# A change to a kernel

A Trainium2 kernel in raw Bass. Each change is traced through the code before it is run; then its result is given, and at the end why.

## The inputs

From the reference program:

~~~python
D_MODEL = 1024
BATCH = 1
SEQ = 1024
DEPTH = 2
DEC_BATCH = 8
DEC_SEQ = 4
PAST_LEN = 512
PAGE_SIZE = 128
N_MIXERS = 2
N_A_LAYERS = (DEPTH + 1) // 2
N_B_LAYERS = DEPTH // 2
N_HEADS = 8
HEAD_DIM = D_MODEL // N_HEADS
N_KV_HEADS = 2
GROUP = N_HEADS // N_KV_HEADS
IDX_HEADS = 8
IDX_DIM = 64
TOPK_MAX = 256
Q_BLOCK = 128
POOL_WINDOWS = (2, 4, 8, 16)
N_POOL_GROUPS = len(POOL_WINDOWS)
POOL_GROUP_DIM = D_MODEL // N_POOL_GROUPS
POOL_STATE = max(POOL_WINDOWS) - 1
D_FF = 4 * D_MODEL
RMS_EPS = 1e-6
Q_W = N_HEADS * HEAD_DIM
KV_W = N_KV_HEADS * HEAD_DIM
QI_W = IDX_HEADS * IDX_DIM
PROJ_SPLITS = (Q_W, Q_W + KV_W, Q_W + 2 * KV_W, Q_W + 2 * KV_W + QI_W, Q_W + 2 * KV_W + QI_W + IDX_DIM)
D_PROJ = Q_W + 2 * KV_W + QI_W + IDX_DIM + IDX_HEADS
kernel_name = 'dsa_pool_hybrid_step'
_drawn_inputs = setup_inputs
def setup_inputs(seed: int = 0) -> dict:
    key = jax.random.key(seed)
    ks = jax.random.split(key, 24)
    f32 = jnp.float32
    n_pages = PAST_LEN // PAGE_SIZE
    n_used = DEC_BATCH * n_pages
    n_pool = n_used + n_used // 4
    def nrm(k, shape, s):
        return jax.random.normal(k, shape, f32) * s
    page_table = jax.random.permutation(ks[6], n_pool)[:n_used].reshape(DEC_BATCH, n_pages).astype(jnp.int32)
    return {
        'x_prompt': nrm(ks[0], (BATCH, SEQ, D_MODEL), 1.0),
        'x_sample': nrm(ks[1], (DEC_BATCH, DEC_SEQ, D_MODEL), 1.0),
        'cache_k': nrm(ks[2], (N_A_LAYERS, n_pool, PAGE_SIZE, N_KV_HEADS, HEAD_DIM), 1.0),
        'cache_v': nrm(ks[3], (N_A_LAYERS, n_pool, PAGE_SIZE, N_KV_HEADS, HEAD_DIM), 1.0),
        'cache_kidx': nrm(ks[4], (N_A_LAYERS, n_pool, PAGE_SIZE, IDX_DIM), 1.0),
        'state_pool': nrm(ks[5], (N_B_LAYERS, DEC_BATCH, POOL_STATE, D_MODEL), 1.0),
        'page_table': page_table,
        'c_prompt': nrm(ks[7], (BATCH, D_MODEL), 1.0),
        'c_sample': nrm(ks[8], (DEC_BATCH, D_MODEL), 1.0),
        'norm_mix_g': 1.0 + nrm(ks[9], (DEPTH, D_MODEL), 0.05),
        'norm_ffn_g': 1.0 + nrm(ks[10], (DEPTH, D_MODEL), 0.05),
        'w_mod': nrm(ks[11], (DEPTH, D_MODEL, 6 * D_MODEL), 0.5 * D_MODEL ** -0.5),
        'b_mod': nrm(ks[12], (DEPTH, 6 * D_MODEL), 0.02),
        'dsa_w_in': nrm(ks[13], (N_A_LAYERS, D_MODEL, D_PROJ), D_MODEL ** -0.5),
        'dsa_w_o': nrm(ks[14], (N_A_LAYERS, N_HEADS * HEAD_DIM, D_MODEL), (N_HEADS * HEAD_DIM) ** -0.5),
        'pool_w': nrm(ks[15], (N_B_LAYERS, N_POOL_GROUPS, POOL_GROUP_DIM, POOL_GROUP_DIM), POOL_GROUP_DIM ** -0.5),
        'pool_scale': 1.0 + nrm(ks[16], (N_B_LAYERS, D_MODEL), 0.1),
        'w_up': nrm(ks[17], (DEPTH, D_MODEL, D_FF), D_MODEL ** -0.5),
        'w_down': nrm(ks[18], (DEPTH, D_FF, D_MODEL), D_FF ** -0.5),
        'final_norm_g': 1.0 + nrm(ks[19], (D_MODEL,), 0.05),
    }
def setup_inputs(seed=0):
    import zlib
    import numpy as np
    out = dict(_drawn_inputs(seed))
    spreads = {}
    factors = {}
    for name, (base, spread) in spreads.items():
        noise = np.random.default_rng([zlib.crc32(name.encode()), seed]).standard_normal(out[name].shape)
        drawn = base * np.exp(spread * noise) if base else spread * noise
        out[name] = __import__('jax').numpy.asarray(drawn.astype(out[name].dtype))
    for name, factor in factors.items():
        out[name] = (out[name] * factor).astype(out[name].dtype)
    return out
~~~

## The kernel

This version passes the check below. Parts that the changes do not touch are left out, as marked.

~~~python
from contextlib import ExitStack
import numpy as np
import concourse.bass as bass
from concourse import mybir
ALU = mybir.AluOpType
ACT = mybir.ActivationFunctionType
F32 = mybir.dt.float32
F32R = mybir.dt.float32r
I32 = mybir.dt.int32
D = 1024
SEQ = 1024
NB = 8
DT = 4
# ... lines 14 to 16 left out
HEADS = 8
# ... lines 18 to 22 left out
TOPK = 256
PS = 15
QW, KW, IW = HEADS * HD, KV * HD, IH * ID
EPS = 1e-6
P = 128
KT8 = D // P
NS = NB * DT
ROWS = SEQ + NS
NC = 3
CW = ROWS // NC
LASTP = SEQ - 2 * CW
TILES = SEQ // P
NVEC = 6 * KT8
UNIT = KT8 * P
SL = PAST + DT
SAMPLE_K = min(TOPK, SL // 4)
# ... lines 39 to 44 left out
TILE_OF = [6, 4, 5, None, 7, 2, 3]
COL_OF = {t: c for c, t in enumerate(TILE_OF)}
LATE, EARLY = slice(0, 4), slice(4, 7)
LATE_V, LATE_A, EARLY_A, EARLY_V = [0, 1], [2, 3], [4, 5], 6
SIGNED = slice(2, 6)
S_COL = COL_OF[None]
BITS = 31
SR = 4
AHEAD = 3
FB = 8
# ... lines 55 to 61 stand in the diff
G_O = G_IN + 3 * N_IN
G_MLP0 = G_O + 24
G_POOL = G_MLP0 + 24 * FB
G_MLP1 = G_POOL + 24
C_ID, C_CM, C_ONE, C_EH, C_SEL, C_RB, C_CMS, C_INV = 0, 128, 256, 260, 388, 452, 708, 712
C_K = C_INV + 64
C_1 = C_K + 35
C_FOLD = C_1 + P
C_ALL = C_FOLD + 9
MG = 4
MGW = P // MG
def constants():
# ... lines 74 to 91 left out
    ks = np.array([SAMPLE_K if t is None else TOPK for t in TILE_OF])
# ... lines 93 to 96 left out
def hybrid_step(nc, x_prompt, x_sample, cache_k, cache_v, cache_kidx, state_pool, page_table, c_prompt, c_sample,
# ... lines 98 to 100 left out
    with ctx:
        top = [(nc.sbuf_base + 63) // 64 * 64]
        def at(name, shape, dt, offset):
            assert offset + 4 * int(np.prod(shape[1:])) <= nc.sbuf_usable_end, name
            return nc.alloc_sbuf_tensor_at(name, shape, dt, offset=offset)
        def sb(name, shape, dt=F32):
# ... lines 107 to 116 left out
        cst = sb("cst", [P, C_ALL])
        mod = sb("mod", [P, 2, NVEC, 9])
# ... lines 119 to 131 left out
        hhi = sb("hhi", [P, KT8, ROWS], F32R)
        hlo = sb("hlo", [P, KT8, ROWS], F32R)
# ... lines 134 to 158 left out
        nv, nr, ny, nz = (put(name, [P, TILES + 1]) for name in ("nv", "nr", "ny", "nz"))
        diag = put("diag", [P, TILES + 1, P])
        tt = put("tt", [P, 4, CW])
        ts = put("ts", [P, KT8, NS])
# ... lines 163 to 227 left out
        def bank(i):
            return pair[i // 2][:, i % 2, :]
        def wide(i):
            return pair[i][:, :, :].rearrange("p a b -> p (a b)")
        ident = cst[:, C_ID:C_ID + P]
# ... lines 233 to 250 left out
        up_ready, up_empty = sem("up_ready"), sem("up_empty")
        down_ready, down_empty = sem("down_ready"), sem("down_empty")
        square_done, hid_square, hid_ready = sem("square_done"), sem("hid_square"), sem("hid_ready")
        sqx_ready, acc_done = sem("sqx_ready"), sem("acc_done")
        acc_first, sq_ready, sq_used = sem("acc_first"), sem("sq_ready"), sem("sq_used")
        stat_mm, nr_ready, ny_ready, diag_ready, root_mm = (sem(n) for n in (
            "stat_mm", "nr_ready", "ny_ready", "diag_ready", "root_mm"))
        t_ready, hh_ready, hs_done, hf_ready = sem("t_ready"), sem("hh_ready"), sem("hs_done"), sem("hf_ready")
        vchain, pchain = sem("vchain"), sem("pchain")
# ... lines 260 to 283 left out
        split_hi, vlo, gated, lo_done = sem("split_hi"), sem("vlo"), sem("gated"), sem("lo_done")
# ... lines 285 to 295 left out
        def chain(eng, ins, key, signal):
            eng.wait_ge(signal, signalled(ins, key, signal))
# ... lines 298 to 307 left out
        MOD_LIST = ([(0, m) for m in range(M_FIRST)] + [(1, m) for m in range(MOD_STEPS)]
                    + [(0, m) for m in range(M_FIRST, MOD_STEPS)])
        def load_mod_step(sp, n, dst, signal):
            layer, m = MOD_LIST[n]
            sp.dma_start(dst, w_mod[layer, :, m * 256:(m + 1) * 256].rearrange(
                "(k p) c -> p k c", p=P)).then_inc(signal, 16)
        M_INDEX, M_SELECT = 8, 30
# ... lines 315 to 321 left out
        def mod_product(pe, out, weights, ks=range(KT8)):
# ... lines 323 to 333 left out
        def mod_bias(dve, n, src):
            layer, m = MOD_LIST[n]
            dve.wait_ge(mod_t, n + 1)
            dve.tensor_tensor(mod[:, layer, 2 * m:2 * m + 2, :], src[:, 0:18].rearrange("p (a b) -> p a b", a=2),
                              bmod[:, NVEC * layer + 2 * m:NVEC * layer + 2 * m + 2].unsqueeze(2)
                              .to_broadcast([P, 2, 9]), ALU.add).then_inc(mod_done, 1)
# ... lines 340 to 350 left out
        def raw_count(u):
            return 16 * (u // 2 + 1)
        def load_unit(sp, u, dst, src, first=False):
            if not first:
                sp.wait_ge(hi_ready, u - 1)
                sp.wait_ge(lo_ready, u - 1)
            sp.dma_start(dst, src).then_inc(raw_in[u % 2], 16)
        def raw8(slot):
            return wraw[:, slot, :].rearrange("p (k c) -> p k c", k=KT8)
        def split_unit_hi(act, u, slot, landed, free):
            act.wait_ge(raw_in[slot], landed)
            if free is not None:
                act.wait_ge(*free)
            act.activation(whi[:, slot, :], wraw[:, slot, :], ACT.Copy).then_inc(hi_ready, 1)
        def split_unit_lo(pool, u, slot):
            pool.wait_ge(hi_ready, u + 1)
            pool.tensor_tensor(wlo[:, slot, :], wraw[:, slot, :], whi[:, slot, :], ALU.subtract).then_inc(lo_ready, 1)
        FIRST = [(0, 0), (1, 0), (0, 1), (1, 1), (0, 2), (1, 2)]
        IN_TURN = FIRST + [(d, c) for d in range(2, KT8) for c in range(NC)]
        def turn_bank(d, c):
# ... lines 371 to 377 stand in the diff
        def products(pe, out, slot, w, cols, ks, hi, lo, c, ready=None):
            wh = whi[:, slot, :].rearrange("p (k c) -> p k c", c=w)
            wl = wlo[:, slot, :].rearrange("p (k c) -> p k c", c=w)
            r = slice(c * CW, (c + 1) * CW)
            for n, (kw, kr) in enumerate(ks):
                if ready is not None:
                    ready(c, kr)
                a, b = wh[:, kw, cols], wl[:, kw, cols]
                pe.matmul(out, a, hi[:, kr, r], start=(n == 0), stop=False)
                pe.matmul(out, a, lo[:, kr, r], start=False, stop=False)
                last = pe.matmul(out, b, hi[:, kr, r], start=False, stop=(n == len(ks) - 1))
            return last
        def residual(dve, g, c, d, layer, gate, ps=None):
            dve.wait_ge(down_ready, g + 1)
            dve.wait_ge(down_empty, g)
            ps = bank(3 + c) if ps is None else ps
            n = CW if c < 2 else LASTP
            xs = x[:, d, c * CW:c * CW + n]
            ins = dve.scalar_tensor_tensor(out=xs, in0=ps[:, 0:n], scalar=mod[:, layer, gate + d, 0:1], in1=xs,
                                           op0=ALU.mult, op1=ALU.add)
            if c == 2:
                tmp = small[:, 32:64]
                dve.tensor_tensor(tmp.rearrange("p (b t) -> p b t", t=DT),
                                  ps[:, LASTP:CW].rearrange("p (b t) -> p b t", t=DT),
                                  mod[:, layer, gate + d, 1:9].unsqueeze(2).to_broadcast([P, NB, DT]),
                                  ALU.mult).then_inc(gated, 1)
                return True
            ins.then_inc(down_empty, 1)
            return False
        def residual_end(dve, gate_count, d):
            dve.wait_ge(gated, gate_count)
            xs = x[:, d, SEQ:ROWS]
# ... lines 410 to 465 stand in the diff
            chain(dve, dve.tensor_tensor(ts[:], x[:, :, SEQ:ROWS], roots(dve, n, SEQ, ROWS).unsqueeze(1)
                                         .to_broadcast([P, KT8, NS]), ALU.mult), "v", vchain)
            for t in range(DT):
                src = four(ts[:])[:, :, :, t]
                ins = dve.tensor_tensor(src, src, mod[:, layer, shift + 8:shift + 16, 1:9], ALU.mult)
            chain(dve, ins, "v", vchain)
            for t in range(DT):
                ins = dve.tensor_tensor(four(dst)[:, :, :, t], four(ts[:])[:, :, :, t],
                                        mod[:, layer, shift:shift + 8, 1:9], ALU.add)
            return ins
# ... lines 476 to 482 left out
        def shifted(act, i, layer, shift, dst):
            c, d = divmod(i, KT8)
            w = CW if c < 2 else LASTP
            return act.activation(dst[:, d, c * CW:c * CW + w], tt[:, i % 4, 0:w], ACT.Identity,
                                  bias=mod[:, layer, shift + d, 0:1])
        def split_rows_scalar(act, n, layer, shift):
            tb = T_BASE[split_norms[n]]
            for i in range(24):
                if i == 16:
                    act.wait_ge(t_ready, tb + 17)
                    act.activation(hhi[:, :, SEQ:ROWS], ts[:], ACT.Copy).then_inc(hh_ready, 1)
                act.wait_ge(t_ready, tb + i + 1 + i // 16)
# ... lines 495 to 501 stand in the diff
                r = slice(c * CW, c * CW + w)
                dve.wait_ge(hh_ready, base + i + 1 + i // 16)
                dve.scalar_tensor_tensor(out=hlo[:, d, r], in0=tt[:, i % 4, 0:w],
                                         scalar=mod[:, layer, shift + d, 0:1], in1=hhi[:, d, r],
                                         op0=ALU.add, op1=ALU.subtract).then_inc(lo_done, 1)
            norm_diagonals(dve, n)
            for i in range(24):
                if i == 16:
                    sample_scaled(dve, n, layer, shift, ts[:]).then_inc(t_ready, 1)
                    dve.wait_ge(hh_ready, base + 17)
# ... lines 512 to 524 stand in the diff
            def _(sp):
                sp.dma_start(cst[:], consts).then_inc(cst_in, 16)
                sp.dma_start(crow[0:1, :], c_prompt).then_inc(crow_in, 16)
                sp.dma_start(crow[1:9, :], c_sample).then_inc(crow_in, 16)
                def load_mod(n):
                    if n >= 4:
                        sp.wait_ge(mod_mm, n - 3)
                    load_mod_step(sp, n, mraw[:, n % 4], mraw_in[n % 4])
                def load_x(i):
                    if i >= 4:
                        sp.wait_ge(xt_ready, i - 3)
                    src = x_prompt[0, i * P:(i + 1) * P, :] if i < TILES else x_sample.rearrange("b t d -> (b t) d")
                    sp.dma_start(xrow[0:src.shape[0], i % 4, :], src).then_inc(xrow_in[i % 4], 16)
# ... lines 538 to 541 left out
                for i, src in enumerate((norm_mix_g, norm_ffn_g)):
                    sp.dma_start(vrow[16 * i:16 * i + 16, 0, :],
                                 src.rearrange("l (a b) -> (l a) b", b=P)).then_inc(vrow_in, 16)
# ... lines 545 to 641 left out
        with nc.Block() as block:
            @block.sync
            def _(sp):
                for u in range(2, N_IN):
                    cols = u_in_cols(u)
# ... lines 647 to 1178 left out
        with nc.Block() as block:
# ... lines 1180 to 1254 left out
            def _(dve):
# ... lines 1256 to 1293 left out
                for G in range(2):
                    dve.wait_ge(sres_t, G + 1)
                    for h in range(HEADS):
                        g = h // GROUP
                        src = bank(6 + G)[:, g * P:(g + 1) * P].rearrange("p (b h t) -> p h b t", h=HEADS, t=DT)
# ... lines 1299 to 1302 left out
        with nc.Block() as block:
# ... lines 1304 to 1352 left out
            def _(act):
# ... lines 1354 to 1365 left out
                for n in range(N + AHEAD):
                    if n < N:
                        L = P * (qk_list[n][0] + 1)
                        act.wait_ge(neg_done, n + 1)
                        act.activation(ss[:, n % SR, 0:L], ss[:, n % SR, 0:L], ACT.Exp,
                                       bias=small[:, 4 + n % SR:5 + n % SR],
# ... lines 1372 to 1382 left out
            def _(dve):
                def recip(n):
                    dve.wait_ge(exp_done, n + 1)
                    dve.reciprocal(small[:, 12 + n % SR:13 + n % SR], small[:, 8 + n % SR:9 + n % SR]).then_inc(rec_done, 1)
# ... lines 1387 to 1396 left out
                for n in range(N + AHEAD + 3):
                    if n < N:
# ... lines 1399 to 1409 left out
                        chain(dve, dve.tensor_tensor_reduce(ss[:, n % SR, 0:L], wide(1 + n % 2)[:, 0:L], mask, 1.0,
                                                            LEAST, ALU.add, ALU.max, small[:, n % SR:n % SR + 1]),
                              "v", vchain)
                        dve.tensor_scalar(small[:, 4 + n % SR:5 + n % SR], small[:, n % SR:n % SR + 1], -SC_ATT, None,
                                          ALU.mult).then_inc(neg_done, 1)
                    if 1 <= n <= N:
# ... lines 1416 to 1426 stand in the diff
                        "(k p) c -> p k c", p=P))
            @block.scalar
            def _(act):
                split_unit_hi(act, U_O, U_O % 2, raw_count(U_O), (down_ready, 3 * (U_O - 1)))
                for i in range(24):
                    c, k = divmod(i, KT8)
                    r = slice(c * CW, (c + 1) * CW)
                    act.activation(hhi[:, k, r], qt[:, k, r], ACT.Copy).then_inc(split_hi, 1)
# ... lines 1435 to 1481 stand in the diff
            order = [(f, c) for f in range(4) for c in range(NC)]
            order_first = FIRST + order[6:]
            def slot(k):
                return (u0 + k) % 2
            def up_bank(f, c, first):
                return bank(3 + c if first and f == 1 else c)
            with nc.Block() as block:
                @block.sync
                def _(sp):
# ... lines 1491 to 1495 left out
                    def load(u_wait, s, dst, src):
                        sp.wait_ge(hi_ready, u_wait)
                        sp.wait_ge(lo_ready, u_wait)
                        sp.dma_start(dst, src).then_inc(raw_in[s], 16)
                    def raw4(s):
                        return wraw[:, s, :].rearrange("p (k c) -> p k c", k=4)
                    def steps(i, ks):
                        for k in ks:
                            u = u0 + k - 1
                            if k < 4:
                                load(i * 8 + u, slot(k), raw8(slot(k)), up_src(i * 512, k))
                            else:
                                load(i * 8 + u, slot(k), raw4(slot(k)), down_src(i * 512, k - 4))
# ... lines 1509 to 1517 left out
                def _(act):
                    def unit(i, k):
                        landed = raw_count(u0 + k)
                        act.wait_ge(raw_in[slot(k)], i * 64 + landed)
                        if k < 2:
                            act.wait_ge(down_ready, i * 24 + (g0 - 6 + 6 * k))
                        elif k < 6:
                            done = 5 if k == 2 and isinstance(i, int) and i == 0 else 3 * (k - 1)
                            act.wait_ge(up_ready, i * 12 + (h0 + done))
                        else:
                            act.wait_ge(down_ready, i * 24 + (g0 + 6 * (k - 5)))
                        act.activation(whi[:, slot(k), :], wraw[:, slot(k), :], ACT.Copy).then_inc(hi_ready, 1)
                    def hidden(i, p, f, c, first):
                        act.wait_ge(up_ready, i * 12 + (h0 + p + 1))
                        if h0 + p >= 3:
                            act.wait_ge(hid_ready, i * 12 + (h0 + p - 2))
                        elif not isinstance(i, int):
                            act.wait_ge(hid_ready, i * 12 + (p - 2))
                        act.activation(relu[:, p % 3, :], up_bank(f, c, first)[:, 0:CW], ACT.Relu).then_inc(up_empty, 1)
                        act.wait_ge(up_empty, i * 12 + (h0 + p + 1))
                        act.activation(hidh[:, f, c * CW:(c + 1) * CW], relu[:, p % 3, :],
                                       ACT.Square).then_inc(square_done, 1)
                    def steps(i, ahead):
                        first = isinstance(i, int) and i == 0
                        behind = {4: 2, 5: 3, 8: 4, 11: 5} if first else {2: 2, 5: 3, 8: 4, 11: 5}
                        for p, (f, c) in enumerate(order_first if first else order):
                            hidden(i, p, f, c, first)
                            if p in behind:
                                unit(i, behind[p])
                        unit(i, 6)
                        unit(i, 7)
# ... lines 1549 to 1558 stand in the diff
                    steps(FB - 1, False)
                    for m in range(KT8):
                        for c in range(NC):
                            act.wait_ge(down_empty, 24 * (FB - 1) + g0 + 3 * m + c + 1)
# ... lines 1563 to 1573 stand in the diff
                def _(pe):
                    def weights(i, k):
# ... lines 1576 to 1586 stand in the diff
                                     [(k, k) for k in range(KT8)], hhi, hlo, c,
                                     ready=norm_rows(pe, split_norms[n_in]) if first and p < 6 else None
                                     ).then_inc(up_ready, 1)
                        for m in range(KT8):
                            if m % 2 == 0:
                                weights(i, 4 + m // 2)
                            for c in range(NC):
                                if m == 0:
                                    pe.wait_ge(hid_ready, i * 12 + (h0 + 10 + c))
                                pe.wait_ge(down_empty, i * 24 + (g0 + 3 * m + c - 2))
# ... lines 1597 to 1607 stand in the diff
                    def steps(i, first=False):
                        for p, (f, c) in enumerate(order_first if first else order):
                            g = h0 + p
                            dve.wait_ge(up_empty, i * 12 + (g + 1))
                            dve.tensor_tensor(squ[:, p % 3, :], relu[:, p % 3, :], relu[:, p % 3, :],
                                              ALU.mult).then_inc(hid_square, 1)
                            dve.wait_ge(square_done, i * 12 + (g + 1))
                            dve.wait_ge(hid_square, i * 12 + (g + 1))
                            dve.tensor_tensor(hidl[:, f, c * CW:(c + 1) * CW], squ[:, p % 3, :],
                                              hidh[:, f, c * CW:(c + 1) * CW], ALU.subtract).then_inc(hid_ready, 1)
                        for m in range(KT8):
                            for c in range(NC):
                                if residual_at(i, 24, g0 + 3 * m + c, c, m):
                                    dve.wait_ge(gated, i * 8 + (gates0 + m + 1))
                                    xs = x[:, m, SEQ:ROWS]
# ... lines 1623 to 1629 stand in the diff
        mlp_block(0, U_MLP0, G_MLP0, KT8)
        with nc.Block() as block:
            @block.sync
            def _(sp):
                sp.dma_start(srow[:], state_pool[0].rearrange("b s d -> (b s) d")).then_inc(srow_in, 16)
            @block.tensor
            def _(pe):
                norm_spread(pe, 2)
                pe.wait_ge(srow_in, 16)
                for k in range(KT8):
                    ins = pe.transpose(bank(k // 4)[:, (k % 4) * 120:(k % 4 + 1) * 120], srow[:, k * P:(k + 1) * P],
                                       ident_of(120))
                ins.then_inc(srow_t, 1)
            @block.scalar
# ... lines 1644 to 1650 stand in the diff
                norm_diagonals(dve, 2)
                for i in range(24):
                    if i >= 4:
                        dve.wait_ge(hf_ready, i - 3)
                    scaled(dve, 2, i, 1, 0).then_inc(t_ready, 1)
                sample_scaled(dve, 2, 1, 0, hf[:, :, SEQ:ROWS])
        with nc.Block() as block:
# ... lines 1658 to 1668 left out
            def _(act):
                act.wait_ge(srow_t, 1)
                for a in range(2):
                    act.activation(exs[:, 4 * a:4 * a + 4, :, 0:PS],
                                   bank(a)[:, 0:480].rearrange("p (k b s) -> p k b s", k=4, b=NB),
                                   ACT.Copy).then_inc(srow_done, 1)
                def upper(d):
                    act.wait_ge(pooled_done, d + 1)
                    act.activation(hhi[:, d, :], pooled[:, d % 2, :], ACT.Copy).then_inc(pooled_hi, 1)
# ... lines 1678 to 1698 left out
            def windows(eng, d, key, signal):
                src, dst = ext[:, d % 2], ext[:, 2 + d % 2]
                for k in range(d // 2 + 1):
                    n = 1 << k
                    lo = 2 * n - 1
# ... lines 1704 to 1708 left out
                    src, dst = dst, src
# ... lines 1710 to 1745 left out
            def _(dve):
# ... lines 1747 to 1756 left out
                def lower(d):
                    dve.wait_ge(pooled_hi, d + 1)
                    dve.tensor_tensor(hlo[:, d, :], pooled[:, d % 2, :], hhi[:, d, :], ALU.subtract).then_inc(vlo, 1)
                for g in range(4):
                    w = 2 << g
                    e = exs[:, 2 * g:2 * g + 2]
                    for k in range(g + 1):
                        n = 1 << k
                        lo = 2 * n - 1
# ... lines 1766 to 1770 left out
                    for d in (2 * g, 2 * g + 1):
                        dve.wait_ge(ext_ready, d + 1)
                        if d % 2 == 0:
                            src = windows(dve, d, "v", vchain)
# ... lines 1775 to 1875 left out
    for i, shape in enumerate(_OUTS):
# ... lines 1877 to 1880 left out
~~~

## The check

Each version is built for the chip and then run in the instruction-level simulator with its race detector on. The run must end, and the outputs must be finite and agree with the reference within bounds. A version can fail by a data race, a semaphore race, a deadlock, NaN or inf, wrong values, a read of memory that it has not written, or a refusal by the build. The simulator fills memory that was never written with NaN and refuses most reads of bytes that still belong to an earlier tile.

## Change 1, to the kernel above

~~~diff
--- before.py
+++ after.py
@@ -55,7 +55,7 @@
 U_IN, N_IN = 0, 17
 U_KIWI = 12
 U_O = U_IN + N_IN
-U_MLP0 = U_O + 8
+U_MLP0 = U_O + 16
 U_POOL = U_MLP0 + 8 * FB
 U_MLP1 = U_POOL + 2
 G_IN = 0
@@ -371,7 +371,10 @@
             return bank(c if d == 1 else 3 + c)
         def norm_rows(pe, sn):
             def ready(c, k):
-                pe.wait_ge(lo_done, 24 * sn + 8 * c + k + 1)
+                if sn == split_norms[1]:
+                    pe.wait_ge(lo_done, L_BASE[sn] + 8 * (c // 2) + k + 1)
+                else:
+                    pe.wait_ge(lo_done, L_BASE[sn] + 8 * c + k + 1)
                 if c == 2 and k == 0:
                     pe.wait_ge(hs_done, sn + 1)
             return ready
@@ -410,56 +413,96 @@
             dve.tensor_tensor(xs, xs, small[:, 32:64], ALU.add).then_inc(down_empty, 1)
         acc_rows = acc[:, :, :].rearrange("p c w -> p (c w)")
         split_norms = {0: 0, 1: 1, 3: 2}
-        T_BASE = (0, 25, 74)
+        T_BASE = (0, 25, 66)
+        H_BASE = (0, 25, 42)
+        L_BASE = (0, 24, 40)
+        PHASED = (1,)
+        FRONT = 2 * CW
+        PART0 = [n + sum(p < n for p in PHASED) for n in range(5)]
+        ROOT0 = [(TILES + 1) * n + sum(p < n for p in PHASED) for n in range(5)]
+        def part_cols(n, part):
+            return slice(0, TILES + 1) if n not in PHASED else (slice(0, 6), slice(6, TILES + 1))[part]
+        def sq_place(n, d, c):
+            if n not in PHASED:
+                return 21 * (n - 1) + 3 * (d - 1) + c
+            return 21 * (n - 1) + (2 * (d - 1) + c if c < 2 else 14 + d - 1)
+        def sq_before(n, d, c):
+            return sq_place(n, d - 1, c) + 1
         def square(act, n, d, c):
             src = x[:, d, c * CW:(c + 1) * CW]
             if d == 0:
                 act.activation(acc[:, c, :], src, ACT.Square).then_inc(acc_first, 1)
                 return
-            i = 21 * (n - 1) + 3 * (d - 1) + c
+            i = sq_place(n, d, c)
             if i >= 4:
                 act.wait_ge(sq_used, i - 3)
             act.activation(sq[:, i % 4, :], src, ACT.Square).then_inc(sq_ready, 1)
-        def add_squares(pool, n, d):
-            for c in range(NC):
-                i = 21 * (n - 1) + 3 * (d - 1) + c
+        def add_squares(pool, n, d, chunks=range(NC)):
+            for c in chunks:
+                i = sq_place(n, d, c)
                 if d == 1:
                     pool.wait_ge(acc_first, 3 * (n - 1) + c + 1)
                 else:
-                    pool.wait_ge(sq_used, i - 2)
+                    pool.wait_ge(sq_used, sq_before(n, d, c))
                 pool.wait_ge(sq_ready, i + 1)
                 pool.tensor_tensor(acc[:, c, :], acc[:, c, :], sq[:, i % 4, :], ALU.add).then_inc(sq_used, 1)
         ROW0 = [P * t for t in range(TILES)] + [ROWS - P]
-        def norm_tensor(pe, n):
-            for t, r in enumerate(ROW0):
+        ROW0_PHASED = [0, P, 2 * P, 3 * P, 4 * P, FRONT - P, FRONT, FRONT + P, ROWS - P]
+        STAT = 400
+        def norm_tensor(pe, n, part=0):
+            cols = part_cols(n, part)
+            for t in range(cols.start, cols.stop):
+                r = (ROW0_PHASED if n in PHASED else ROW0)[t]
                 if n:
-                    pe.wait_ge(sq_used, 21 * n - 2 + (r + P - 1) // CW)
-                ins = pe.matmul(bank(0)[:, t:t + 1], acc_rows[:, r:r + P], cst[:, C_ONE:C_ONE + 1], start=True,
-                                stop=True)
+                    pe.wait_ge(sq_used, sq_place(n, KT8 - 1, (r + P - 1) // CW) + 1)
+                ins = pe.matmul(bank(5)[:, STAT + t:STAT + t + 1], acc_rows[:, r:r + P], cst[:, C_ONE:C_ONE + 1],
+                                start=True, stop=True)
             ins.then_inc(stat_mm, 1)
-        def norm_root(act, n):
-            act.wait_ge(nr_ready, n + 1)
-            act.activation(ny[:], nr[:], ACT.Sqrt).then_inc(ny_ready, 1)
-        def norm_diagonals(dve, n):
-            dve.wait_ge(stat_mm, n + 1)
-            chain(dve, dve.tensor_scalar(nv[:], bank(0)[:, 0:TILES + 1], EPS, None, ALU.add), "v", vchain)
-            dve.reciprocal(nr[:], nv[:]).then_inc(nr_ready, 1)
-            dve.wait_ge(ny_ready, n + 1)
-            chain(dve, dve.tensor_tensor(nr[:], ny[:], ny[:], ALU.mult), "v", vchain)
-            chain(dve, dve.scalar_tensor_tensor(out=nr[:], in0=nr[:], scalar=-0.5, in1=nv[:], op0=ALU.mult,
-                                                op1=ALU.mult), "v", vchain)
-            chain(dve, dve.scalar_tensor_tensor(out=nz[:], in0=nr[:], scalar=1.5, in1=ny[:], op0=ALU.add,
-                                                op1=ALU.mult), "v", vchain)
-            for t in range(TILES + 1):
-                dve.tensor_scalar(diag[:, t, :], ident, nz[:, t:t + 1], None, ALU.mult).then_inc(diag_ready, 1)
-        def norm_spread(pe, n):
-            for t in range(TILES + 1):
-                pe.wait_ge(diag_ready, (TILES + 1) * n + t + 1)
-                out = wide(3)[:, t * P:(t + 1) * P] if t < TILES else bank(5)[:, 0:NS]
-                src = diag[:, t, :] if t < TILES else diag[:, t, P - NS:P]
-                pe.matmul(out, cst[:, C_1:C_1 + P], src, start=True, stop=True).then_inc(root_mm, 1)
+        def norm_root(act, n, part=0):
+            cols = part_cols(n, part)
+            act.wait_ge(nr_ready, PART0[n] + part + 1)
+            act.activation(ny[:, cols], nr[:, cols], ACT.Sqrt).then_inc(ny_ready, 1)
+        def norm_diagonals(dve, n, part=0):
+            cols = part_cols(n, part)
+            v, r, y, z = nv[:, cols], nr[:, cols], ny[:, cols], nz[:, cols]
+            k = cols.stop - cols.start
+            dve.wait_ge(stat_mm, PART0[n] + part + 1)
+            chain(dve, dve.tensor_scalar(v, bank(5)[:, STAT + cols.start:STAT + cols.stop], EPS, None, ALU.add), "v",
+                  vchain)
+            dve.reciprocal(r, v).then_inc(nr_ready, 1)
+            dve.wait_ge(ny_ready, PART0[n] + part + 1)
+            chain(dve, dve.tensor_tensor(r, y, y, ALU.mult), "v", vchain)
+            chain(dve, dve.scalar_tensor_tensor(out=r, in0=r, scalar=-0.5, in1=v, op0=ALU.mult, op1=ALU.mult), "v",
+                  vchain)
+            chain(dve, dve.scalar_tensor_tensor(out=z, in0=r, scalar=1.5, in1=y, op0=ALU.add, op1=ALU.mult), "v", vchain)
+            dve.tensor_tensor(diag[:, cols, :], ident.unsqueeze(1).to_broadcast([P, k, P]),
+                              z.unsqueeze(2).to_broadcast([P, k, P]), ALU.mult).then_inc(diag_ready, 1)
+        def norm_spread(pe, n, part=0):
+            cols = part_cols(n, part)
+            pe.wait_ge(diag_ready, PART0[n] + part + 1)
+            def spread(out, t, lo):
+                pe.matmul(out, cst[:, C_1:C_1 + P], diag[:, t, lo:lo + out.shape[1]], start=True,
+                          stop=True).then_inc(root_mm, 1)
+            if n not in PHASED:
+                for t in range(TILES):
+                    spread(wide(3)[:, t * P:(t + 1) * P], t, 0)
+            elif part == 0:
+                for t in range(5):
+                    spread(wide(3)[:, t * P:(t + 1) * P], t, 0)
+                spread(wide(3)[:, 5 * P:FRONT], 5, 6 * P - FRONT)
+            else:
+                for t in (6, 7):
+                    r = ROW0_PHASED[t]
+                    spread(wide(3)[:, r:r + P], t, 0)
+                spread(wide(3)[:, FRONT + 2 * P:SEQ], 8, FRONT + 2 * P - ROW0_PHASED[8])
+            if cols.stop == TILES + 1:
+                spread(bank(5)[:, 0:NS], TILES, P - NS)
         def roots(dve, n, lo, hi):
-            dve.wait_ge(root_mm, (TILES + 1) * n + (4 * ((hi + 511) // 512) if hi <= SEQ else TILES + 1))
+            if n in PHASED:
+                done = 6 if hi <= FRONT else TILES + 2
+            else:
+                done = 4 * ((hi + 511) // 512) if hi <= SEQ else TILES + 1
+            dve.wait_ge(root_mm, ROOT0[n] + done)
             return wide(3)[:, lo:hi] if hi <= SEQ else bank(5)[:, lo - SEQ:hi - SEQ]
         def sample_scaled(dve, n, layer, shift, dst):
             four = lambda a: a.rearrange("p k (b t) -> p k b t", t=DT)
@@ -495,7 +538,7 @@
                 shifted(act, i, layer, shift, hhi).then_inc(hh_ready, 1)
         def split_rows_vector(dve, n, layer, shift):
             sn = split_norms[n]
-            base = 25 * sn
+            base = H_BASE[sn]
             def lower(i):
                 c, d = divmod(i, KT8)
                 w = CW if c < 2 else LASTP
@@ -512,13 +555,59 @@
                     dve.tensor_tensor(hlo[:, :, SEQ:ROWS], ts[:], hhi[:, :, SEQ:ROWS],
                                       ALU.subtract).then_inc(hs_done, 1)
                 if i >= 4:
-                    dve.wait_ge(lo_done, 24 * sn + i - 3)
+                    dve.wait_ge(lo_done, L_BASE[sn] + i - 3)
                 scaled(dve, n, i, layer, shift).then_inc(t_ready, 1)
                 if i >= 2:
                     lower(i - 2)
             lower(22)
             lower(23)
-            dve.wait_ge(lo_done, 24 * sn + 24)
+            dve.wait_ge(lo_done, L_BASE[sn] + 24)
+        SN1 = split_norms[1]
+        tt_front = at("tt_front", [P, 2, FRONT], F32, tt.manual_sbuf_range[0])
+        BACK = SEQ - FRONT
+        def front_scaled(dve, k, layer, shift):
+            if k >= 2:
+                dve.wait_ge(lo_done, L_BASE[SN1] + k - 1)
+            dve.scalar_tensor_tensor(out=tt_front[:, k % 2, :], in0=x[:, k, 0:FRONT],
+                                     scalar=mod[:, layer, shift + 8 + k, 0:1], in1=roots(dve, 1, 0, FRONT),
+                                     op0=ALU.mult, op1=ALU.mult).then_inc(t_ready, 1)
+        def front_shifted(act, k, layer, shift):
+            act.wait_ge(t_ready, T_BASE[SN1] + k + 1)
+            act.activation(hhi[:, k, 0:FRONT], tt_front[:, k % 2, :], ACT.Identity,
+                           bias=mod[:, layer, shift + k, 0:1]).then_inc(hh_ready, 1)
+        def front_lower(dve, k, layer, shift):
+            dve.wait_ge(hh_ready, H_BASE[SN1] + k + 1)
+            dve.scalar_tensor_tensor(out=hlo[:, k, 0:FRONT], in0=tt_front[:, k % 2, :],
+                                     scalar=mod[:, layer, shift + k, 0:1], in1=hhi[:, k, 0:FRONT],
+                                     op0=ALU.add, op1=ALU.subtract).then_inc(lo_done, 1)
+        def back_scalar(act, layer, shift):
+            act.wait_ge(t_ready, T_BASE[SN1] + KT8 + 1)
+            act.activation(hhi[:, :, SEQ:ROWS], ts[:], ACT.Copy).then_inc(hh_ready, 1)
+            for k in range(KT8):
+                act.wait_ge(t_ready, T_BASE[SN1] + KT8 + 1 + k + 1)
+                act.activation(hhi[:, k, FRONT:SEQ], tt[:, k % 4, 0:BACK], ACT.Identity,
+                               bias=mod[:, layer, shift + k, 0:1]).then_inc(hh_ready, 1)
+        def back_vector(dve, layer, shift):
+            def lower(k):
+                dve.wait_ge(hh_ready, H_BASE[SN1] + KT8 + 1 + k + 1)
+                dve.scalar_tensor_tensor(out=hlo[:, k, FRONT:SEQ], in0=tt[:, k % 4, 0:BACK],
+                                         scalar=mod[:, layer, shift + k, 0:1], in1=hhi[:, k, FRONT:SEQ],
+                                         op0=ALU.add, op1=ALU.subtract).then_inc(lo_done, 1)
+            sample_scaled(dve, 1, layer, shift, ts[:]).then_inc(t_ready, 1)
+            for k in range(KT8):
+                if k >= 4:
+                    dve.wait_ge(lo_done, L_BASE[SN1] + KT8 + k - 3)
+                dve.scalar_tensor_tensor(out=tt[:, k % 4, 0:BACK], in0=x[:, k, FRONT:SEQ],
+                                         scalar=mod[:, layer, shift + 8 + k, 0:1], in1=roots(dve, 1, FRONT, SEQ),
+                                         op0=ALU.mult, op1=ALU.mult).then_inc(t_ready, 1)
+                if k == 1:
+                    dve.wait_ge(hh_ready, H_BASE[SN1] + KT8 + 1)
+                    dve.tensor_tensor(hlo[:, :, SEQ:ROWS], ts[:], hhi[:, :, SEQ:ROWS], ALU.subtract).then_inc(hs_done, 1)
+                if k >= 2:
+                    lower(k - 2)
+            lower(KT8 - 2)
+            lower(KT8 - 1)
+            dve.wait_ge(lo_done, L_BASE[SN1] + 2 * KT8)
         NH = M_FIRST
         with nc.Block() as block:
             @block.sync
@@ -1416,11 +1505,18 @@
                         recip(n - 1)
                     if n >= AHEAD + 3 and (n - AHEAD - 2) % GROUP == 0:
                         take_pv(n - AHEAD - 3)
+        O_TURN = ([(0, 0), (1, 0), (0, 1), (1, 1)] + [(d, c) for d in range(2, KT8) for c in range(2)]
+                  + [(d, 2) for d in range(KT8)])
+        O_LAST = [max(p for p, (d, c) in enumerate(O_TURN) if d == j % KT8 and (c == 2) == (j >= KT8)) for j in range(16)]
+        O_UNIT_AT = {O_LAST[j - 2]: j for j in range(2, 18)}
+        B0 = 2 * KT8
+        def o_bank(p):
+            return bank(1 + p % 4)
         with nc.Block() as block:
             @block.sync
             def _(sp):
-                for u in range(U_O + 2, U_MLP0):
-                    load_unit(sp, u, raw8(u % 2), dsa_w_o[0, :, (u - U_O) * P:(u - U_O + 1) * P].rearrange(
+                for j in range(2, 16):
+                    load_unit(sp, U_O + j, raw8((U_O + j) % 2), dsa_w_o[0, :, (j % KT8) * P:(j % KT8 + 1) * P].rearrange(
                         "(k p) c -> p k c", p=P))
                 for k in range(2):
                     load_unit(sp, U_MLP0 + k, raw8((U_MLP0 + k) % 2), w_up[0, :, k * P:(k + 1) * P].rearrange(
@@ -1435,47 +1531,68 @@
                     if i == 7:
                         u = U_O + 1
                         split_unit_hi(act, u, u % 2, raw_count(u), (down_ready, 3 * (u - 1)))
-                for d in range(KT8):
-                    u = U_O + d + 2
-                    if u < U_MLP0:
-                        split_unit_hi(act, u, u % 2, raw_count(u), (down_ready, G_O + 5 if d == 0 else 3 * (u - 1)))
-                    for c in range(NC):
-                        act.wait_ge(down_empty, G_O + IN_TURN.index((d, c)) + 1)
-                        square(act, 1, d, c)
+                for p, (d, c) in enumerate(O_TURN):
+                    if p in O_UNIT_AT:
+                        u = U_O + O_UNIT_AT[p]
+                        split_unit_hi(act, u, u % 2, raw_count(u), (down_ready, G_O + p + 1))
+                    if B0 + 2 <= p < B0 + 6:
+                        if p == B0 + 2:
+                            norm_root(act, 1, 0)
+                        for k in (2 * (p - B0 - 2), 2 * (p - B0 - 2) + 1):
+                            front_shifted(act, k, 0, 24)
+                    act.wait_ge(down_empty, G_O + p + 1)
+                    square(act, 1, d, c)
             @block.gpsimd
             def _(pool):
                 for u in range(U_O, U_O + 2):
                     split_unit_lo(pool, u, u % 2)
-                for d in range(KT8):
-                    u = U_O + d + 2
-                    if u < U_MLP0:
+                for p, (d, c) in enumerate(O_TURN):
+                    if p in O_UNIT_AT:
+                        u = U_O + O_UNIT_AT[p]
                         split_unit_lo(pool, u, u % 2)
                     if d:
-                        add_squares(pool, 1, d)
+                        add_squares(pool, 1, d, (c,))
             @block.tensor
             def _(pe):
                 def row_parts(c, k):
                     pe.wait_ge(vlo, KT8 * c + k + 1)
-                for p, (d, c) in enumerate(IN_TURN):
-                    u = U_O + d
-                    if c == 0:
+                for p, (d, c) in enumerate(O_TURN):
+                    u = U_O + d + (KT8 if c == 2 else 0)
+                    if c != 1:
                         pe.wait_ge(hi_ready, u + 1)
                         pe.wait_ge(lo_ready, u + 1)
-                    if d >= 2:
-                        pe.wait_ge(down_empty, G_O + p - 2)
-                    products(pe, turn_bank(d, c)[:, 0:CW], u % 2, P, slice(0, P), [(k, k) for k in range(KT8)],
+                    if p >= 4:
+                        pe.wait_ge(down_empty, G_O + p - 3)
+                    products(pe, o_bank(p)[:, 0:CW], u % 2, P, slice(0, P), [(k, k) for k in range(KT8)],
                              hhi, hlo, c, ready=row_parts if d < 2 else None).then_inc(down_ready, 1)
-                norm_tensor(pe, 1)
+                    if p == B0 + 1:
+                        norm_tensor(pe, 1, 0)
+                    if p == B0 + 2:
+                        norm_spread(pe, 1, 0)
+                norm_tensor(pe, 1, 1)
             @block.vector
             def _(dve):
+                def add_up(p):
+                    d, c = O_TURN[p]
+                    if residual(dve, G_O + p, c, d, 0, 16, o_bank(p)):
+                        residual_end(dve, d + 1, d)
                 for i in range(24):
                     c, k = divmod(i, KT8)
                     r = slice(c * CW, (c + 1) * CW)
                     dve.wait_ge(split_hi, i + 1)
                     dve.tensor_tensor(hlo[:, k, r], qt[:, k, r], hhi[:, k, r], ALU.subtract).then_inc(vlo, 1)
-                for p, (d, c) in enumerate(IN_TURN):
-                    if residual(dve, G_O + p, c, d, 0, 16, turn_bank(d, c)):
-                        residual_end(dve, d + 1, d)
+                for p in range(B0 + 2):
+                    add_up(p)
+                norm_diagonals(dve, 1, 0)
+                for k in range(KT8):
+                    front_scaled(dve, k, 0, 24)
+                    if k:
+                        front_lower(dve, k - 1, 0, 24)
+                    if k % 2:
+                        add_up(B0 + 2 + k // 2)
+                front_lower(dve, KT8 - 1, 0, 24)
+                for p in range(B0 + 6, len(O_TURN)):
+                    add_up(p)
         def mlp_block(layer, u0, g0, gates0):
             h0 = 12 * FB * layer
             n_in, n_out = 2 * layer + 1, 2 * layer + 2
@@ -1549,10 +1666,14 @@
                         if ahead:
                             unit(i + 1, 0)
                             unit(i + 1, 1)
-                    norm_root(act, n_in)
-                    unit(0, 0)
-                    unit(0, 1)
-                    split_rows_scalar(act, n_in, layer, 24)
+                    if n_in in PHASED:
+                        norm_root(act, n_in, 1)
+                        back_scalar(act, layer, 24)
+                    else:
+                        norm_root(act, n_in)
+                        unit(0, 0)
+                        unit(0, 1)
+                        split_rows_scalar(act, n_in, layer, 24)
                     steps(0, True)
                     with act.Fori(1, FB - 1) as i:
                         steps(i, True)
@@ -1563,11 +1684,14 @@
                             square(act, n_out, m, c)
                 @block.gpsimd
                 def _(pool):
-                    with pool.Fori(0, FB) as i:
-                        for k in range(8):
+                    def steps(i, ks):
+                        for k in ks:
                             pool.wait_ge(hi_ready, i * 8 + (u0 + k + 1))
                             pool.tensor_tensor(wlo[:, slot(k), :], wraw[:, slot(k), :], whi[:, slot(k), :],
                                                ALU.subtract).then_inc(lo_ready, 1)
+                    steps(0, range(2 if n_in in PHASED else 0, 8))
+                    with pool.Fori(1, FB) as i:
+                        steps(i, range(8))
                     for m in range(1, KT8):
                         add_squares(pool, n_out, m)
                 @block.tensor
@@ -1576,11 +1700,11 @@
                         pe.wait_ge(hi_ready, i * 8 + (u0 + k + 1))
                         pe.wait_ge(lo_ready, i * 8 + (u0 + k + 1))
                     def steps(i, first):
-                        if first:
-                            weights(i, 1)
                         for p, (f, c) in enumerate(order_first if first else order):
-                            if c == 0 and not (first and f < 2):
+                            if c == 0:
                                 weights(i, f)
+                            if first and n_in in PHASED and p == 2:
+                                norm_spread(pe, n_in, 1)
                             if not (first and p < 6):
                                 pe.wait_ge(up_empty, i * 12 + (h0 + p - 2))
                             products(pe, up_bank(f, c, first)[:, 0:CW], slot(f), P, slice(0, P),
@@ -1597,11 +1721,11 @@
                                 products(pe, bank(3 + c)[:, 0:CW], slot(4 + m // 2), 256,
                                          slice((m % 2) * P, (m % 2 + 1) * P), [(k, k) for k in range(4)],
                                          hidh, hidl, c).then_inc(down_ready, 1)
-                    norm_spread(pe, n_in)
+                    if n_in not in PHASED:
+                        norm_spread(pe, n_in)
                     steps(0, True)
                     with pe.Fori(1, FB) as i:
                         steps(i, False)
-                    pe.wait_ge(up_empty, h0 + 12 * FB)
                     norm_tensor(pe, n_out)
                 @block.vector
                 def _(dve):
@@ -1623,7 +1747,11 @@
                                     dve.tensor_tensor(xs, xs, small[:, 32:64], ALU.add).then_inc(down_empty, 1)
                     def residual_at(i, per, g, c, d):
                         return residual(dve, i * per + g, c, d, layer, 40)
-                    split_rows_vector(dve, n_in, layer, 24)
+                    if n_in in PHASED:
+                        norm_diagonals(dve, n_in, 1)
+                        back_vector(dve, layer, 24)
+                    else:
+                        split_rows_vector(dve, n_in, layer, 24)
                     steps(0, True)
                     with dve.Fori(1, FB) as i:
                         steps(i)
@@ -1644,7 +1772,7 @@
             def _(act):
                 norm_root(act, 2)
                 for i in range(24):
-                    act.wait_ge(t_ready, 50 + i + 1)
+                    act.wait_ge(t_ready, 42 + i + 1)
                     shifted(act, i, 1, 0, hf).then_inc(hf_ready, 1)
             @block.vector
             def _(dve):
~~~

### Trace

1. Hunks in order.
- `U_MLP0` becomes 33: `U_POOL` 97, `U_MLP1` 99.
- `norm_rows`: new `lo_done` counts.
- Norm helpers: `T_BASE`, `H_BASE`, `L_BASE`, `PART0`, `ROOT0`, `sq_place`; statistics move to `bank(5)[:, 400+t]`; one `diag_ready` per part; `norm_spread`, `roots`.
- `split_rows_vector` uses the new bases; `tt_front` aliases `tt`; front and back helpers are new.
- Output projection: `O_TURN`, 16 units, `o_bank` 1 to 4, part 0 of norm 1 inside the block.
- `mlp_block`: phased start, `weights` order, `up_empty` wait removed.
- Pool block: 50 becomes 42.

2. Constants. CW=352, LASTP=320, FRONT=704, BACK=320, U_O=17, G_O=51, G_MLP0=75, B0=16, SN1=1, PART0=[0,1,3,4,5], ROOT0=[0,9,19,28,37]. `tt_front` is 2×704 = 1408 floats and `tt` is 4×352 = 1408, so the alias stays inside `tt`.

3. Counts. Norm 1 raises `t_ready` 8+1+8=17 times: 25 to 42, matching the pool block's 42; 25+24 was not the old 50, but norm 0 and old norm 1 each gave 25, so 50 was right. The pool norm adds 24, giving 66 = T_BASE[2]. `hh_ready` goes 25 to 42, `lo_done` 24 to 40. `root_mm`: part 0 gives 6, part 1 gives 3+1, total 10, so 9+10=19. `diag_ready`, `stat_mm`, `nr_ready`, `ny_ready` rise once per part. All agree with the tables.

4. `sq_place(1)`: c<2 gives 0..13, c=2 gives 14..20, which is the order of `O_TURN` without d=0. `acc_first` comes at p=0, 2, 16 for c=0,1,2, matching waits 1,2,3. `norm_tensor` part 0: rows up to 703, chunk 0 waits 13, chunk 1 waits 14. Part 1: t=6 starts at row 704, waits 21. Part 0 reads acc columns below 704 only.

5. Units. O_LAST = [2,3,5,7,9,11,13,15,16,…,23]. So j=2 at p=2, j=3 at 3, j=4 at 5, …, j=9 at 15, j=10 at 16, …, j=17 at 23. The wait `down_ready ≥ G_O+p+1` is the last product on that slot. Product p=4 needs unit 19, split at ScalarE's p=2 after `down_ready` 54. Product 16 needs unit 25, split at p=13. Units 33, 34 are split here, so `steps(0, range(2,8))` on GpSimd starts at unit 35 with wait `hi_ready ≥ 36`, in sequence.

6. Is there a cycle round p=17..19? TensorE after product 17 waits `sq_used ≥ 14`: square 13 is p=15; GpSimd before it runs `split_unit_lo(26)`, needing ScalarE's split at p=15, needing product 15. Those are all earlier. After product 18 TensorE waits `diag_ready ≥ 2`; VectorE needs `ny_ready ≥ 2`; ScalarE at p=18 first splits unit 29 (needs product 18, issued, and a load needing `lo_ready ≥ 28`, unit 27, done at GpSimd's p=16), then `norm_root`. At p=19 ScalarE splits unit 30, needing product 19, which needs unit 28 and `down_empty ≥ 67` (residual 15). Later trips need product p and residual p−4, both available. No cycle forms.

7. `hhi`/`hlo` columns 0:704 are overwritten by `front_shifted` while c=2 products read 704:1056. The last readers are products 14, 15. Chain: product 15, `down_ready`, residual, square, `sq_used`, `stat_mm`, `diag_ready`, `root_mm`, `t_ready`. Ordered by that chain.

8. `tt_front` slot k%2. `front_scaled(k)` waits `lo_done ≥ 24+k−1`, that is `front_lower(k−2)`, which waited for `front_shifted(k−2)`. VectorE order is scaled(k), lower(k−1), so lower(k−2) is already issued. `back_vector` writes `tt` in the next block; VectorE passes `stat_mm ≥ 3` and several `vchain` waits first, which order it after its own `front_lower` reads, though no `lo_done ≥ 32` wait is printed.

9. PSUM in the projection block. `o_bank` uses 1..4; product p waits `down_empty ≥ G_O+p−3`, residual p−4, the same bank. `wide(3)` is banks 6, 7; spreads of 128 columns stay in a bank, and 640:704 takes `diag[:,5,64:128]`, rows 640..703, correct. Bank 5: `norm_tensor(1,0)` writes 400..405, read by VectorE after `stat_mm ≥ 2`; `norm_tensor(1,1)` writes 406..408 after `sq_used ≥ 21`, which follows residual 23, after `norm_diagonals` on VectorE. Banks 1, 2 and 5 to 7 held attention results; their last readers are left out.

10. PSUM in `mlp_block(0)`. The Trainium skill, page "PSUM — Partial Sum Buffer", says engines must be kept apart per bank and quadrant, not by address. Products p=0,1 use banks 0, 3; they wait `lo_done` 25..32, already met. At p==2 `norm_spread(1,1)` writes bank 7 columns and `bank(5)[:,0:32]` after `diag_ready ≥ 3`, which follows VectorE's read of bank 5 through `vchain`. VectorE reads banks 5 and 7 only after `root_mm ≥ 19`, the last spread. Product p=5 writes bank 5 after `hs_done ≥ 2`, past `sample_scaled`. The ScalarE read of bank 0 meanwhile is a different bank.

11. Deadlock in that block? `norm_spread` needs `ny_ready ≥ 3`, ScalarE's first instruction. ScalarE then runs `back_scalar`, needing `t_ready` 34..42 from VectorE, needing `root_mm ≥ 19`, issued after products 0, 1 that need only units 33, 34. Chunk 2 waits `lo_done ≥ 24+8+k+1`, the back `lower(k)`. `unit(0,2)` waits `up_ready ≥ 5` as before. It runs through.

12. The removed `up_empty` wait guarded bank 0. The statistics now land in bank 5, the c=2 down bank. `norm_tensor(pe, n_out)` at t=0 waits `sq_place(n,7,0)+1` = 21(n−1)+19, the add for (7,0) only. The last product (7,2) writes `bank(5)[:,0:352]` and `residual` reads it on VectorE after `down_ready`, first `ps[:,0:320]`, then `ps[:,320:352]`. Is the t=0 matmul into `bank(5)[:,400]` ordered after those reads? The wait covers residual (7,0), its square and its add; residual (7,2) comes two residuals later on VectorE. For t=2 (rows 256..383) the wait is chunk 1; only t=5 (row 767) waits for chunk 2. So matmuls t=0..4 have no semaphore edge to residual (7,2).

13. Timing of step 12. TensorE finishes product (7,2), 12 fp32r matmuls per product. By then residual (7,0), its square and add may be finished, provided GpSimd has caught up on its 21 adds; `sq_used ≥ i−3` keeps ScalarE and GpSimd close. TensorE then issues t=0,1 at once while VectorE starts reading bank 5 on the same `down_ready`. The bytes are disjoint (400+ against 0..351) but bank and all four quadrants are shared, which the page counts as a collision. The `start=True` bit clearing leaves data intact, so values would be unaffected in themselves.

14. Remaining. The same unguarded pattern recurs at the end of layer 1's MLP. The broadcast `tensor_tensor` into `diag` has both SBUF inputs on partition 0; stride-0 inputs appear as with `mod` and are SBUF fp32. Lines for norm 0 and the final norm are left out; the helpers' defaults give norm 0 the same counts except `diag_ready`, used only inside them. `weights(i,f)` at c==0 covers f=0 at p=0 and f=1 at p=1.

15. Weighing. Counts, unit slots and waits close. The one open fault is step 12: an unordered TensorE write and VectorE read of bank 5 at the end of `mlp_block(0)`, missing on every schedule as an edge, and a bank conflict by the skill's rule. It is not a byte overlap, so a detector working by address would stay silent. The forecast is a data race as a PSUM bank conflict.

Verdict before the run: it fails with a data race (chance of passing: 42 in 100).

### Result

The version failed with a data race.

~~~text
PsumBankConflict: PSUM bank conflict (core 0): DVE READ(pair2) and the earlier PE WRITE(pair2) both use PSUM bank 5, partitions 0-31, and nothing orders them: the earlier instruction is PE instruction #7886 and engine DVE is only synchronized with PE instructions through #7884.
Prior Instruction I-12187 :  PE Matmult wait:S[sq_used]>=40 out=[dt.float32@pair2_set+913:[[1024, 128], [1, 1]]] in=[dt.float32@cst_49_set+256:[[948, 128], [1, 1]], dt.float32@acc_87_set+128:[[1056, 128], [1, 128]]] start_tensor_calc=True stop_tensor_calc=True tile_size=(128, 128) tile_position=(0, 0) 
Current Instruction I-12674 : DVE TensorScalarPtr wait:S[down_empty]>=R[DVE_tmp_12665] out=[dt.float32@x_63_set+8096:[[8448, 128], [1, 320]]] in=[dt.float32@pair2_set+512:[[1024, 128], [1, 320]], dt.float32@mod_50_set+423:[[864, 128], [1, 1]], dt.float32@x_63_set+8096:[[8448, 128], [1, 320]]] op0=AluOpType.mult reverse0=False op1=AluOpType.add reverse1=False apply_transpose=False is_tensor_scalar_addr=False is_scalar_tensor_tensor=True is_tensor_tensor_scan=False negate_second_output=False 
~~~

## Trying a fix

Step 12 found this: `sq_used>=40` belongs to the `n=2`, `t=1` matmul at `pair2` 913, bank 5 column 401, and the DVE read is the residual of (7, 2). TensorE must wait for the last residual. Placing that in `norm_tensor` covers norms 2, 3 and 4.

~~~diff
--- before.py
+++ after.py
@@ -451,4 +451,6 @@
         STAT = 400
         def norm_tensor(pe, n, part=0):
+            if n and n not in PHASED:
+                pe.wait_ge(down_empty, (0, 0, G_POOL, G_MLP1, G_MLP1 + 24 * FB)[n])
             cols = part_cols(n, part)
             for t in range(cols.start, cols.stop):
~~~

Each count is reached by the last residual, whose final bank 5 read precedes its increment, so every statistics matmul now follows it. The later matmuls already needed the last square, which needs that residual, so no new cycle appears. Norm 1 keeps its early start. The risk is in left-out lines: the pool block's count, likely 24, and bank 5 uses round norms 3 and 4 that this stop hid. Chance of passing: 76 in 100.

The patched version passed the check.

The run confirms that the three added counts end the conflict and bring no deadlock in the simulator; the patched version was not run on a chip. The patch cures the fault and gives up any overlap of statistics matmuls t=0 to 4 with the last residuals. "must wait" holds only while these statistics share a bank with the c=2 down product. The pool block's count and banks were guessed from left-out lines, and the waits for norms 3 and 4 were not tested alone.

## Why change 1 failed

The rule comes from the Trainium skill, "PSUM — Partial Sum Buffer", and the message agrees: two engines are kept apart per bank and quadrant, even on disjoint columns. On a chip an overlap in time raises status 1004 and can corrupt the read (not run).

The kernel before the change kept the statistics in `bank(0)`, away from the down banks `bank(3 + c)`, and its wait `pe.wait_ge(up_empty, h0 + 12 * FB)` put their write after ScalarE's last `Relu` read.

The trace in hindsight. Step 12 decided it, naming the bank, the pair and the wait 21(n−1)+19.

False in step 12: "only t=5 (row 767) waits for chunk 2"; t=5 to 8 all do, t=5 is the first. False in step 7: `hlo` is overwritten by `front_lower`, not by `front_shifted`, which writes only `hhi`. False in step 10: "VectorE reads banks 5 and 7 only after `root_mm ≥ 19`"; `norm_diagonals(dve, 1, 1)` reads bank 5 earlier, after `stat_mm` ≥ 3. Incomplete in step 9: "Banks 1, 2 and 5 to 7 held attention results"; the printed `wide(1 + n % 2)` covers banks 2 to 5, so banks 3 and 4 are missing from the list.

The message settles step 15's doubt: between two engines in PSUM the detector works by bank and quadrant. Step 14's repeat at norm 4 is covered in the patched version by the count `G_MLP1 + 24 * FB`. Steps 9 and 14 rested on left-out lines; the patched version keeps step 8's `tt` reuse and passes in the simulator only.

To carry over. When a small matmul output is moved into spare columns of another PSUM bank, list every access, read or write, that another engine may make to that bank at that point. Check that each one in a shared quadrant is ordered before or after the matmul, because accesses that overlap in time collide even on disjoint columns.
